# Wide causal mask setup handshake and masked row-maximum reduction in the prompt attention stage

A Trainium2 kernel in raw Bass, reviewed for correctness before it was run.

## The reference

~~~python
import jax, jax.numpy as jnp
from jax import lax
import numpy as np
D_MODEL = 1024
BATCH = 1
SEQ = 2048
DEPTH = 1
DEC_BATCH = 1
DEC_SEQ = 32
PAST_LEN = 2048
CHUNK = 64
CONV_DIM = D_MODEL // 2
CONV_W = 3
N_HEADS = 8
HEAD_DIM = 64
ATT_DIM = N_HEADS * HEAD_DIM
QBLOCK = 128
FORGET_BIAS = 2.0
LN_EPS = 1e-5
ALPHA = (2.0 * DEPTH) ** 0.25
BETA = (8.0 * DEPTH) ** -0.25
IN_COLS = 4 * CONV_DIM + 3 * ATT_DIM + N_HEADS + ATT_DIM + 2 * D_MODEL
kernel_name = "hybrid_shortconv_fox_stream_step"
def _split_points():
    sizes = [CONV_DIM] * 4 + [ATT_DIM] * 3 + [N_HEADS, ATT_DIM]
    pts, acc = [], 0
    for s in sizes:
        acc += s
        pts.append(acc)
    return pts
def _layer_norm(x, g, b):
    xf = x.astype(jnp.float32)
    mu = jnp.mean(xf, axis=-1, keepdims=True)
    var = jnp.mean(jnp.square(xf - mu), axis=-1, keepdims=True)
    y = (xf - mu) * lax.rsqrt(var + LN_EPS) * g.astype(jnp.float32) + b.astype(jnp.float32)
    return y.astype(x.dtype)
def _fox_attention(q, k, v, cq, ck, q_offset):
    b, tq, h, dh = q.shape
    tk = k.shape[1]
    qb = min(QBLOCK, tq)
    nb = tq // qb
    scale = dh ** -0.5
    q_blocks = q.reshape(b, nb, qb, h, dh).swapaxes(0, 1)
    cq_blocks = cq.reshape(b, nb, qb, h).swapaxes(0, 1)
    q_pos = (q_offset + jnp.arange(tq, dtype=jnp.int32)).reshape(nb, qb)
    k_pos = jnp.arange(tk, dtype=jnp.int32)
    ck_t = ck.swapaxes(1, 2)
    def one_block(args):
        qblk, cblk, pblk = args
        logits = jnp.einsum('bqhd,bkhd->bhqk', qblk, k, preferred_element_type=jnp.float32) * scale
        logits = logits + cblk.swapaxes(1, 2)[..., None] - ck_t[:, :, None, :]
        mask = k_pos[None, :] <= pblk[:, None]
        logits = jnp.where(mask, logits, -jnp.inf)
        probs = jax.nn.softmax(logits, axis=-1)
        return jnp.einsum('bhqk,bkhd->bqhd', probs.astype(v.dtype), v)
    out = lax.map(one_block, (q_blocks, cq_blocks, q_pos))
    return out.swapaxes(0, 1).reshape(b, tq, h, dh)
def _trunk_layer(x, w_in, b_f, conv_w, w_proj_a, w_proj_b, w_out, ln_g, ln_b,
                 conv_prev, past_k, past_v, past_logf):
    bsz, t, _ = x.shape
    proj = x @ w_in
    x_a, gate_b, gate_c, z_a, q, k, v, f_logit, z_b, merge = jnp.split(proj, _split_points(), axis=-1)
    u = gate_c * x_a
    if conv_prev is None:
        conv_prev = jnp.zeros((bsz, CONV_W - 1, CONV_DIM), u.dtype)
    full = jnp.concatenate([conv_prev.astype(u.dtype), u], axis=1)
    conv = sum(full[:, i:i + t] * conv_w[i] for i in range(CONV_W))
    y_a = gate_b * conv * jax.nn.silu(z_a)
    new_conv = full[:, -(CONV_W - 1):]
    q = q.reshape(bsz, t, N_HEADS, HEAD_DIM)
    k = k.reshape(bsz, t, N_HEADS, HEAD_DIM)
    v = v.reshape(bsz, t, N_HEADS, HEAD_DIM)
    logf = jax.nn.log_sigmoid(f_logit.astype(jnp.float32) + b_f.astype(jnp.float32))
    if past_k is None:
        c_new = jnp.cumsum(logf, axis=1)
        keys, vals, ck, offset = k, v, c_new, 0
    else:
        c_past = jnp.cumsum(past_logf.astype(jnp.float32), axis=1)
        c_new = c_past[:, -1:] + jnp.cumsum(logf, axis=1)
        keys = jnp.concatenate([past_k.astype(k.dtype), k], axis=1)
        vals = jnp.concatenate([past_v.astype(v.dtype), v], axis=1)
        ck = jnp.concatenate([c_past, c_new], axis=1)
        offset = past_k.shape[1]
    att = _fox_attention(q, keys, vals, c_new, ck, offset).reshape(bsz, t, ATT_DIM)
    y_b = att * jax.nn.silu(z_b)
    g = jax.nn.sigmoid(merge)
    g_a, g_b = g[..., :D_MODEL], g[..., D_MODEL:]
    mixed = g_a * (y_a @ w_proj_a) + g_b * (y_b @ w_proj_b)
    sub = mixed @ w_out
    y = _layer_norm(ALPHA * x + sub, ln_g, ln_b)
    return y, k, v, logf.astype(x.dtype), new_conv
def _run_trunk(x, ln_in_g, ln_in_b, w_in, b_f, conv_w, w_proj_a, w_proj_b, w_out, ln_g, ln_b,
               cache_k=None, cache_v=None, cache_logf=None, state_conv=None):
    h = _layer_norm(x, ln_in_g, ln_in_b)
    ks, vs, lfs, cs = [], [], [], []
    for l in range(DEPTH):
        has_past = cache_k is not None
        h, k, v, lf, cv = _trunk_layer(
            h, w_in[l], b_f[l], conv_w[l], w_proj_a[l], w_proj_b[l], w_out[l], ln_g[l], ln_b[l],
            state_conv[l] if has_past else None,
            cache_k[l] if has_past else None,
            cache_v[l] if has_past else None,
            cache_logf[l] if has_past else None)
        ks.append(k); vs.append(v); lfs.append(lf); cs.append(cv)
    return h, jnp.stack(ks), jnp.stack(vs), jnp.stack(lfs), jnp.stack(cs)
def setup_inputs(seed: int = 0) -> dict:
    key = jax.random.key(seed)
    ks = jax.random.split(key, 18)
    n = jax.random.normal
    f32 = jnp.float32
    return {
        "x_prompt": n(ks[0], (BATCH, SEQ, D_MODEL), f32),
        "x_sample": n(ks[1], (DEC_BATCH, DEC_SEQ, D_MODEL), f32),
        "cache_k": n(ks[2], (DEPTH, DEC_BATCH, PAST_LEN, N_HEADS, HEAD_DIM), f32),
        "cache_v": n(ks[3], (DEPTH, DEC_BATCH, PAST_LEN, N_HEADS, HEAD_DIM), f32),
        "cache_logf": jax.nn.log_sigmoid(FORGET_BIAS + n(ks[4], (DEPTH, DEC_BATCH, PAST_LEN, N_HEADS), f32)),
        "state_conv": n(ks[5], (DEPTH, DEC_BATCH, CONV_W - 1, CONV_DIM), f32),
        "ln_in_g": 1.0 + 0.02 * n(ks[6], (D_MODEL,), f32),
        "ln_in_b": 0.02 * n(ks[7], (D_MODEL,), f32),
        "w_in": n(ks[8], (DEPTH, D_MODEL, IN_COLS), f32) * D_MODEL ** -0.5,
        "b_f": FORGET_BIAS + 0.1 * n(ks[9], (DEPTH, N_HEADS), f32),
        "conv_w": n(ks[10], (DEPTH, CONV_W, CONV_DIM), f32) * CONV_W ** -0.5,
        "w_proj_a": n(ks[11], (DEPTH, CONV_DIM, D_MODEL), f32) * (CONV_DIM ** -0.5 * BETA),
        "w_proj_b": n(ks[12], (DEPTH, ATT_DIM, D_MODEL), f32) * (ATT_DIM ** -0.5 * BETA),
        "w_out": n(ks[13], (DEPTH, D_MODEL, D_MODEL), f32) * (D_MODEL ** -0.5 * BETA),
        "ln_g": 1.0 + 0.02 * n(ks[14], (DEPTH, D_MODEL), f32),
        "ln_b": 0.02 * n(ks[15], (DEPTH, D_MODEL), f32),
    }
def reference(x_prompt, x_sample, cache_k, cache_v, cache_logf, state_conv,
              ln_in_g, ln_in_b, w_in, b_f, conv_w, w_proj_a, w_proj_b, w_out, ln_g, ln_b):
    y_prompt, k_prompt, v_prompt, logf_prompt, conv_prompt = _run_trunk(
        x_prompt, ln_in_g, ln_in_b, w_in, b_f, conv_w, w_proj_a, w_proj_b, w_out, ln_g, ln_b)
    y_sample, k_sample, v_sample, logf_sample, conv_sample = _run_trunk(
        x_sample, ln_in_g, ln_in_b, w_in, b_f, conv_w, w_proj_a, w_proj_b, w_out, ln_g, ln_b,
        cache_k, cache_v, cache_logf, state_conv)
    return (y_prompt, y_sample, k_prompt, v_prompt, logf_prompt, conv_prompt,
            k_sample, v_sample, logf_sample, conv_sample)
_drawn_inputs = setup_inputs
def setup_inputs(seed=0):
    import zlib
    import numpy as np
    out = dict(_drawn_inputs(seed))
    spreads = {}
    factors = {'cache_k': 6.839,
     'cache_v': 5.028,
     'cache_logf': 8.0,
     'state_conv': 4.178,
     'ln_g': 2.875,
     'ln_b': 2.865}
    for name, (base, spread) in spreads.items():
        noise = np.random.default_rng([zlib.crc32(name.encode()), seed]).standard_normal(out[name].shape)
        drawn = base * np.exp(spread * noise) if base else spread * noise
        out[name] = __import__('jax').numpy.asarray(drawn.astype(out[name].dtype))
    for name, factor in factors.items():
        out[name] = (out[name] * factor).astype(out[name].dtype)
    return out
~~~

## The kernel before

This version passed the check below.

Parts that the change does not touch are left out, as marked.

~~~python
from contextlib import ExitStack
import concourse.bass as bass
from concourse import mybir
F32 = mybir.dt.float32
F32R = mybir.dt.float32r
BF16 = mybir.dt.bfloat16
ALU = mybir.AluOpType
ACT = mybir.ActivationFunctionType
AX_X = mybir.AxisListType.X
P = 128
D = 1024
KT = D // P
SEQ = 2048
DEC = 32
PAST = 2048
T = SEQ + DEC
CH = 416
NCH = T // CH
SUB = CH // 4
TAIL = SEQ - (NCH - 1) * CH
H = 8
HD = 64
ATT = H * HD
CONV = 512
CW = 3
NB = SEQ // P
QW = 512
NQ = SEQ // QW
EPS = 1e-5
ALPHA = 2.0 ** 0.25
SCALE = HD ** -0.5
MASKED = -1e30
CKW = SEQ + PAST + DEC
GT = 696
CK = GT // 2
NG = 3
HK = KT // 2
KINDS = [x for j in range(4) for x in (("A1", j), ("KV", j), ("A2", j), ("QZ", j), ("G", 2 * j), ("G", 2 * j + 1))]
PER = len(KINDS)
NSETS = NG * PER
NPRO = 7
MIXED = (1, 3, 4, 6)
LAST_PROMPT = SEQ - 2 * GT
LAST_VALID = T - 2 * GT
NBLK = 6
NORM_AT = (9, 10, 11, 15, 16, 17)
DVE_X0 = (0, 2, 4, 1, 3, 5, 6)
DVE_X = (0, 1, 2, 3, 4, 5, 6)
HIGH_X0 = (0, 2, 3, 4, 1, 5, 6)
HIGH_X = (0, 1, 2, 3, 4, 5, 6)
def build(nc, x_prompt, x_sample, cache_k, cache_v, cache_logf, state_conv, ln_in, w_tiles, w_f, b_f,
# ... lines 52 to 59 left out
    def dram(name, shape):
        return nc.dram_tensor(name, shape, F32, kind="Internal").ap()
# ... lines 62 to 71 left out
    g_out = [nc.alloc_semaphore(name=f"g_out{i}") for i in range(2)]
# ... lines 73 to 79 left out
def tools(nc, ctx, held, tag):
    def sb(name, shape, dt=F32):
        return ctx.enter_context(nc.sbuf_tensor(f"{tag}_{name}", shape, dt))
    def pb(name, shape=(P, 512), dt=F32):
        return ctx.enter_context(nc.psum_tensor(f"{tag}_{name}", list(shape), dt))
    def sem(name):
        held.append(nc.alloc_semaphore(name=f"{tag}_{name}"))
        return held[-1]
    return sb, pb, sem
class Place:
    BASE = 16512
# ... lines 91 to 96 left out
def lead_tensors(nc):
# ... lines 98 to 101 left out
    me.max_in1 = nc.alloc_semaphore(name="at_max_in1")
# ... lines 103 to 120 left out
UNITS = [(i, c) for i in range(NB) for c in range(i // 4 + 1)]
NU = len(UNITS)
LEAD_AT = 2 * PER + 14
LEAD_PER = 5
# ... lines 125 to 155 left out
def front(nc, held, s, g_out, lead, x_prompt, x_sample, ln_in, w_tiles, w_f, b_f, conv_w, cache_logf, state_conv, ident, causal,
          k_prompt, v_prompt, logf_prompt, conv_prompt, k_sample, v_sample, logf_sample, conv_sample):
    with ExitStack() as ctx:
# ... lines 159 to 167 left out
        U = sb("u", [P, GT + 2 * (CW - 1)], 18448)
# ... lines 169 to 238 left out
        BH = slice(CK, GT)
        AH = slice(0, CK)
# ... lines 241 to 654 left out
        def _(act):
# ... lines 656 to 701 left out
            def normalise(n):
                r, b = slice(0, norm_rows(n)), n % 2
                act.wait_ge(coef_done, n + 1)
                act.activation(x_row(n)[r], x_row(n)[r], ACT.Identity, bias=nmr[r, b:b + 1],
                               scale=rstd[r, b:b + 1]).then_inc(xn_done, 1)
            def high_out(n, src):
                act.wait_ge(oh_out[n % 2], oh_before(n))
# ... lines 709 to 751 left out
            for i in range(NSETS + 2):
# ... lines 753 to 817 left out
                if live and i % PER == 4:
                    n = GT if g < NG - 1 else LAST_PROMPT
                    act.wait_ge(summed, g + 1)
                    act.activation(fz[:, 0:n].bitcast(F32R), fcum[:, 0:n], ACT.Copy, scale=-8.0).then_inc(fhi_done, 1)
                    u = uses["logf", g]
                    if g:
# ... lines 824 to 837 left out
                if i == 2 * PER + 10:
                    for half in range(2):
                        act.wait_ge(past_sum, 2 * half + 2)
                        at = slice(half * PAST // 2, (half + 1) * PAST // 2)
                        if half == 0:
                            act.wait_ge(f_done, 2 * NG)
                            act.wait_ge(x_lo, NPRO * NG)
                        act.activation(past_h[half][:, :].bitcast(F32R), past_c[:, at], ACT.Copy, scale=-8.0).then_inc(past_hi, 1)
                if i == 2 * PER + 12:
                    act.wait_ge(summed, NG + 1)
                    tail = slice(LAST_PROMPT, LAST_VALID)
                    act.activation(fz[:, tail].bitcast(F32R), fcum[:, tail], ACT.Copy, scale=-8.0).then_inc(fhi_done, 1)
                if more and made(i + 1, 4):
                    high_w(i + 1, 4)
# ... lines 852 to 862 left out
                if live and i % PER == 2:
                    act.wait_ge(z_done, 2 * g + 2)
                    act.activation(fe, fz, ACT.Abs).then_inc(soft, 1)
                    act.wait_ge(soft, 3 * g + 1)
                    act.activation(fe, fe, ACT.Exp, scale=-1.0).then_inc(soft, 1)
                    act.wait_ge(soft, 3 * g + 2)
                    act.activation(fe, fe, ACT.Ln, bias=1.0).then_inc(soft, 1)
        @block.vector
        def _(dve):
            def stat(n):
# ... lines 873 to 879 left out
                dve.wait_ge(aggr_done, n + 1)
                dve.tensor_scalar(var[r, b:b + 1], mv[r, b, 1:2], EPS, None, ALU.add).then_inc(var_done, 1)
            def coef(n):
                r, b = slice(0, norm_rows(n)), n % 2
# ... lines 884 to 886 left out
            def times_gain(n):
# ... lines 888 to 890 left out
                if n >= NBLK:
                    dve.wait_ge(gained, n + 1)
                    dve.tensor_tensor(x_row(n)[r], x_row(n)[r], shift[r, :], ALU.add).then_inc(h_done, 1)
            def sums_w(i):
                dve.wait_ge(raw_in[i % 2], 32 * (i // 2) + 32)
                dve.wait_ge(*lo_ready(i, 0))
                dve.tensor_tensor(operand(i, 3), operand(i, 0), operand(i, 4), ALU.subtract).then_inc(w_sum, 1)
                dve.tensor_tensor(operand(i, 4), operand(i, 4), operand(i, 5), ALU.add).then_inc(w_sum, 1)
                if i:
                    dve.wait_ge(*lo_ready(i - 1, 1))
# ... lines 901 to 927 left out
            def read_units(us):
                for u in us:
# ... lines 930 to 932 left out
                    dve.wait_ge(unit_done, u + 1)
                    dve.tensor_reduce(piece_max[:, i, c:c + 1], fb[u % 2][:, 0:unit_width(u)], AX_X, ALU.max)\
                       .then_inc(unit_read, 1)
            def whole_max():
                dve.wait_ge(unit_read, NU)
                dve.tensor_reduce(row_max[:, :], piece_max[:, :, :], AX_X, ALU.max).then_inc(maxed, 1)
                dve.wait_ge(maxed, 1)
                dve.tensor_scalar(neg_max[:, 0:NB], row_max[:, :], -1.0, None, ALU.mult).then_inc(maxed, 1)
# ... lines 941 to 944 left out
            def frames(i):
# ... lines 946 to 950 left out
                if g < NG - 1:
                    L = GT
# ... lines 953 to 967 left out
            def taps(i):
                j, r, g = KINDS[i % PER][1], i // 6, i // PER
                L = GT if g < NG - 1 else GT + CW - 1
                for x in range(1, CW):
                    dve.wait_ge(conv_done, 3 * r + x)
                    dve.scalar_tensor_tensor(out=conv[:, 0:L], in0=U[:, x:x + L], scalar=cw[:, j, x:x + 1],
                                             in1=conv[:, 0:L], op0=ALU.mult, op1=ALU.add).then_inc(conv_done, 1)
            def gated(i):
                r, b, g = i // 6, i % 2, i // PER
# ... lines 977 to 1004 left out
            def second_sum(i):
                dve.wait_ge(prod, done(i, 1))
                dve.wait_ge(p1_done, i + 1)
                if i:
                    dve.wait_ge(c12_done, i)
                dve.tensor_tensor(u2[:, :], bank_b[:, 0:CK], p1[:, :], ALU.add).then_inc(u2_done, 1)
            low_x(0, 0)
            low_w(0, 0)
# ... lines 1013 to 1031 left out
            for i in range(NSETS + 2):
# ... lines 1033 to 1056 left out
                if 1 <= i <= NSETS:
                    dve.wait_ge(prod, done(i - 1, 6))
                    dve.wait_ge(c11_done, i)
                    dve.tensor_tensor(res[:, (i - 1) % 2, 0, BH], bank_c[:, 0:CK], u2[:, :], ALU.add).then_inc(c12_done, 1)
                if live and i:
                    second_sum(i)
# ... lines 1063 to 1074 left out
                if live:
                    dve.wait_ge(prod, done(i, 3))
                    if i:
                        dve.wait_ge(c22_done, i)
                    dve.tensor_tensor(u3[:, :], bank_b[:, 0:CK], p1[:, :], ALU.add).then_inc(u3_done, 1)
                read_units(lead_units(i, 3, 4))
                if kind2 == "A2":
# ... lines 1082 to 1089 left out
                if live:
# ... lines 1091 to 1094 left out
                    dve.wait_ge(u3_done, i + 1)
                    dve.tensor_tensor(res[:, b, 1, BH], bank_c[:, 0:CK], u3[:, :], ALU.add).then_inc(c22_done, 1)
                read_units(lead_units(i, 4, 5))
                if i == NSETS - 2:
# ... lines 1099 to 1111 left out
                if live:
                    dve.wait_ge(prod, done(i, 5))
                    dve.tensor_tensor(res[:, b, 1, AH], bank_d[:, 0:CK], u3[:, :], ALU.add).then_inc(c21_done, 1)
                if more and made(i + 1, 1):
                    low_w(i + 1, 1)
# ... lines 1117 to 1133 left out
                if live and i % PER == 1:
                    for c in range(2):
                        at = slice(c * CK, (c + 1) * CK)
                        dve.wait_ge(zl_done, 2 * g + c + 1)
                        dve.scalar_tensor_tensor(out=fz[:, at], in0=fb[c][0:H, 0:CK], scalar=bias[:, :], in1=fcum[:, at],
                                                 op0=ALU.add, op1=ALU.add).then_inc(z_done, 1)
                if live and i % PER == 3:
                    dve.wait_ge(soft, 3 * g + 3)
# ... lines 1142 to 1147 left out
                    dve.tensor_tensor_scan(fcum[:, 0:n], ones[:, 0:1].broadcast_to([H, n]), flf[:, 0:n], last_c[:, :] if g else 0.0,
                                           ALU.mult, ALU.add).then_inc(summed, 1)
                    dve.wait_ge(summed, g + 1)
                    dve.tensor_copy(last_c[:, :], fcum[:, n - 1:n]).then_inc(last_done, 1)
# ... lines 1152 to 1156 left out
                if i in (2 * PER + 8, 2 * PER + 9):
                    for half in range(2):
# ... lines 1159 to 1163 left out
                        dve.tensor_tensor_scan(past_c[:, at], ones[:, 0:1].broadcast_to([H, 512]), past_c[:, at],
                                               past_c[:, q * 512 - 1:q * 512] if q else 0.0, ALU.mult, ALU.add)\
                           .then_inc(past_sum, 1)
                if i == 2 * PER + 11:
                    dve.wait_ge(past_sum, 4)
                    tail = slice(LAST_PROMPT, LAST_VALID)
                    dve.tensor_tensor_scan(fcum[:, tail], ones[:, 0:1].broadcast_to([H, DEC]), flf[:, tail], past_c[:, PAST - 1:PAST],
                                           ALU.mult, ALU.add).then_inc(summed, 1)
                if i == 2 * PER + 13:
                    dve.wait_ge(summed, NG + 1)
# ... lines 1174 to 1183 left out
        def _(pool):
# ... lines 1185 to 1188 left out
            def add_shift(n):
                r = slice(0, norm_rows(n))
                pool.wait_ge(gained, n + 1)
                pool.tensor_tensor(x_row(n)[r], x_row(n)[r], shift[r, :], ALU.add).then_inc(h_done, 1)
            pool.memset(power[:, :], -0.5).then_inc(zeroed, 1)
            pool.memset(rb[:, NBLK - 1, :], 0.0).then_inc(zeroed, 1)
# ... lines 1195 to 1260 left out
def prompt_attention(nc, held, s, g_out, lead, causal):
    st_ = Stage()
    with ExitStack() as ctx:
        _, pb, sem = tools(nc, ctx, held, "at")
        sb = Place(nc, "at")
        HR = HD + 4
# ... lines 1267 to 1269 left out
        RING = 4
# ... lines 1271 to 1297 left out
        unit_read = sem("unit_read")
        mask_turned, mask_made = sem("mask_turned"), sem("mask_made")
        maxed, split, turned, rows_done = sem("maxed"), sem("split"), sem("turned"), sem("rows_done")
        o_read = sem("o_read")
# ... lines 1302 to 1308 left out
        NS = len(steps)
        ends = [steps.index((q, 4 * q + 3)) for q in range(NQ)]
        units = [(i, c) for i in range(NB) for c in range(i // 4 + 1)]
        NU = len(units)
        LEAD = 3
        def step_units(st):
            return range(min(NU, st * 4 // 3), min(NU, (st + 1) * 4 // 3))
        INVERT = 9
        FINISH = {20 + 4 * q + x + x // 2: (q, x) for x in range(3) for q in range(NQ)}
        FINISH_LOW = {st + 5: q for st, (q, x) in FINISH.items() if x == 0}
        TURN = 31
# ... lines 1320 to 1348 left out
        def rcp_load(sp, h):
            sp.wait_ge(rcp_out, 16 * h + 16)
            sp.dma_start(rcp_all[:, :], s["rcps"][h:h + 1, :].broadcast_to([HD, SEQ])).then_inc(rcp_in, 16)
        st_.y_store, st_.sum_store, st_.sums_load, st_.rcp_store, st_.rcp_load = (
            y_store, sum_store, sums_load, rcp_store, rcp_load)
        def sync(sp, sam):
            def load_max(h):
                rows, m = slice(h * HD, (h + 1) * HD), h % 3
                for to, of in ((km[m][0:HD], s["kh"][rows, 0:SEQ]), (qm[m][0:HD], s["qh"][rows, 0:SEQ]),
                               (km[m][HD:HD + 2], s["ck"][:, h:h + 1, 0:SEQ].rearrange("a h t -> a (h t)"))):
                    sp.dma_start(to.bitcast(F32), of).then_inc(max_in[m], 16)
            def load_main(h):
                rows, b = slice(h * HD, (h + 1) * HD), h % 2
                for to, of in ((ks[0:HD, b], s["kh"][rows, 0:SEQ]), (qs[0:HD, b], s["ql"][rows, 0:SEQ]),
                               (ks[HD:P, b], s["kl"][rows, 0:SEQ]), (qs[HD:P, b], s["qh"][rows, 0:SEQ])):
                    sp.dma_start(to.bitcast(F32), of).then_inc(main_in[b], 16)
                for to, of in ((v_hi, s["vh"]), (v_lo, s["vl"])):
                    sp.dma_start(to[:, b, :, 0:HD].bitcast(F32), of[0:SEQ, rows].rearrange("(b p) c -> p b c", p=P))\
                      .then_inc(main_in[b], 16)
            for h in range(H):
                if h == 0:
                    sp.dma_start(mask[:, :], causal).then_inc(const_in, 16)
                if h:
                    sum_store(sp, h - 1, 3)
                    sums_load(sp, h - 1)
                    rcp_store(sp, h - 1)
                    rcp_load(sp, h - 1)
                sp.dma_start(zb[:, h % 2], s["zb"][h * HD:(h + 1) * HD, 0:SEQ]).then_inc(zb_in[h % 2], 16)
                if h + 1 < H:
                    if h:
                        sp.wait_ge(pv_done, NS * h + RING)
                    load_main(h + 1)
                if h + 2 < H:
                    if h == 0:
                        sp.wait_ge(ones_set, 2)
                    load_max(h + 2)
                if h == 1:
                    sam.early_loads(sp)
                if h == H - 1:
                    sam.key_loads(sp)
                sum_store(sp, h, 0)
                sum_store(sp, h, 1)
                if h:
                    y_store(sp, h - 1, 0)
                sum_store(sp, h, 2)
                if h:
                    y_store(sp, h - 1, 1)
                if h + 1 < H:
                    max_rows(sp, h + 1)
                if h:
                    y_store(sp, h - 1, 2)
                    y_store(sp, h - 1, 3)
        def tensor(pe):
            def scores(h, b, st):
                q, kb = steps[st]
                d = max(0, kb - 4 * q)
                keys, cols = slice(kb * P, (kb + 1) * P), slice(d * P, QW)
                asked = slice(q * QW + d * P, (q + 1) * QW)
                if st == 0:
                    if h == 1:
                        pe.wait_ge(ones_set, 4)
                    if h:
                        pe.wait_ge(main_in[b], used(h, 2, 96))
                        pe.wait_ge(m_in[h % 3], used(h, 3, 32))
                pe.wait_ge(lo_done, NS * h + st + 1)
                bank = s_bank[st % RING]
                diagonal = kb >= 4 * q
                pe.matmul(bank[:, cols], ks[:, b, keys], qs[:, b, asked], start=True, stop=False)
                last = pe.matmul(bank[:, cols], km[h % 3][:, keys], qm[h % 3][:, asked], start=False, stop=not diagonal)
                if diagonal:
                    last = pe.matmul(bank[:, d * P:(d + 1) * P], eye_b[:, :], mask_b[:, :], start=False, stop=True)
                last.then_inc(s_done, 1)
            def values(h, b, st):
                q, kb = steps[st]
                d = max(0, kb - 4 * q)
                cols = slice(d * P, QW)
                if kb == 0:
                    pe.wait_ge(o_read, NQ * h + q + 1)
                pe.wait_ge(lo_done, NS * h + st + 1 + RING)
                r = st % RING
                o = o_bank[q % 2][:, cols]
                pe.matmul(o, v_hi[:, b, kb, :], p_hi[:, r, cols], start=(kb == 0), stop=False)
                pe.matmul(o, v_hi[:, b, kb, :], p_lo[:, r, cols], start=False, stop=False)
                pe.matmul(o, v_lo[:, b, kb, :], p_hi[:, r, cols], start=False, stop=(kb == 4 * q + 3))\
                  .then_inc(pv_done, 1)
            def unit(h, b, u, bank):
                i, c = units[u]
                end = min((c + 1) * QW, (i + 1) * P)
                width = end - c * QW
                if u == 0:
                    pe.wait_ge(max_in[h % 3], 48 * (h // 3 + (1 if h % 3 else 0)))
                    if h > 1:
                        pe.wait_ge(rows_done, h - 1)
                pe.wait_ge(unit_read, NU * (h - 1) + u + 1)
                if h == 1 and u == 1:
                    pe.wait_ge(mask_made, 3)
                pe.matmul(bank[:, 0:width], qm[h % 3][0:HD + 2, i * P:(i + 1) * P], km[h % 3][0:HD + 2, c * QW:end],
                          start=True, stop=True).then_inc(unit_done, 1)
            def turn(h):
                pe.wait_ge(split, h)
                pe.transpose(m_bank[0][0:2 * NB, 0:P], neg_max[:, :].bitcast(F32), eye[:, :]).then_inc(turned, 1)
            def head(h, b, more=True, ahead=True):
                for st in range(NS):
                    if st + LEAD < NS:
                        scores(h, b, st + LEAD)
                    elif ahead:
                        scores(h + 1, 1 - b, st + LEAD - NS)
                    if more:
                        for u in step_units(st):
                            unit(h + 1, 1 - b, u, m_bank[u % 2])
                        if st == TURN:
                            turn(h + 1)
                    values(h, b, st)
            pe.matmul(m_bank[1][:, 0:P], mask_b[:, :], eye_b[:, :], start=True, stop=True).then_inc(mask_turned, 1)
            for st in range(LEAD):
                scores(0, 0, st)
            for h in range(H):
                head(h, h % 2, h < H - 1, h < H - 1)
        def upper(act, h, b, q):
            act.wait_ge(y_gated, NQ * h + q + 1)
            if h:
                act.wait_ge(y_out[q], 32 * h)
            act.activation(y_hi[:, q, :], y[0:HD, b, q * QW:(q + 1) * QW], ACT.Copy).then_inc(yh_done, 1)
        st_.upper = upper
        def scalar(act):
            act.sem_inc(lo_done, RING)
            act.sem_inc(pv_done, RING)
            act.sem_inc(unit_read, 2)
            act.sem_inc(o_read, 2)
            def probs(h, st):
                q, kb = steps[st]
                cols = slice(max(0, kb - 4 * q) * P, QW)
                r = st % RING
                act.wait_ge(s_done, NS * h + st + 1)
                act.wait_ge(pv_done, NS * h + st + 1)
                act.activation(p_hi[:, r, cols], s_bank[r][:, cols], ACT.Exp, scale=SCALE)
                act.activation(s_bank[r][:, cols], s_bank[r][:, cols], ACT.Exp, scale=SCALE).then_inc(p_done, 1)
            def copy_rows(h):
                act.wait_ge(turned, h)
                if h > 1:
                    act.wait_ge(m_in[(h - 1) % 3], used(h - 1, 3, 32))
                act.activation(neg_rows[:, :], m_bank[0][0:2 * NB, 0:P], ACT.Copy).then_inc(rows_done, 1)
            for h in range(H):
                for st in range(NS):
                    probs(h, st)
                    if h < H - 1 and st == TURN + 1:
                        copy_rows(h + 1)
                    if st in FINISH and FINISH[st][1] == 2 and h:
                        upper(act, h - 1, 1 - h % 2, FINISH[st][0])
        def invert(dve, h):
            dve.wait_ge(sums_in, 16 * h + 16)
            if h:
                dve.wait_ge(rcp_out, 16 * h)
            dve.reciprocal(rcp[:, :], sums[:, :]).then_inc(rcp_done, 1)
        st_.invert = invert
        def vector(dve, sam):
            def low(h, st):
                q, kb = steps[st]
                cols = slice(max(0, kb - 4 * q) * P, QW)
                r = st % RING
                dve.wait_ge(p_done, NS * h + st + 1)
                dve.tensor_tensor(p_lo[:, r, cols], s_bank[r][:, cols], p_hi[:, r, cols].bitcast(F32), ALU.subtract)\
                   .then_inc(lo_done, 1)
            def unit(h, u, bank):
                i, c = units[u]
                width = min((c + 1) * QW, (i + 1) * P) - c * QW
                dve.wait_ge(unit_done, NU * (h - 1) + u + 1)
                if c < i // 4:
                    dve.tensor_reduce(piece_max[:, i, c:c + 1], bank[:, 0:width], AX_X, ALU.max)\
                       .then_inc(unit_read, 1)
                else:
                    dve.tensor_tensor_reduce(out=bank[:, 0:width], in0=bank[:, 0:width], in1=wide_mask[:, QW - width:QW],
                                             scale=1.0, scalar=MASKED, op0=ALU.add, op1=ALU.max,
                                             accum_out=piece_max[:, i, c:c + 1]).then_inc(unit_read, 1)
            def whole_max(h):
                dve.wait_ge(unit_read, NU * h + 2)
                if h > 1:
                    dve.wait_ge(turned, h - 1)
                dve.tensor_reduce(row_max[:, :], piece_max[:, :, :], AX_X, ALU.max).then_inc(maxed, 1)
                dve.wait_ge(maxed, 2 * h - 1)
                dve.tensor_scalar(neg_max[:, 0:NB], row_max[:, :], -1.0, None, ALU.mult).then_inc(maxed, 1)
                dve.wait_ge(maxed, 2 * h)
                dve.scalar_tensor_tensor(out=neg_max[:, NB:2 * NB], in0=row_max[:, :], scalar=-1.0,
                                         in1=neg_max[:, 0:NB].bitcast(F32), op0=ALU.mult, op1=ALU.subtract)\
                   .then_inc(split, 1)
            def take(h, b, q):
                dve.wait_ge(pv_done, NS * h + ends[q] + 1 + RING)
                if h > 1:
                    dve.wait_ge(yl_done, NQ * (h - 1))
                dve.tensor_copy(y[:, b, q * QW:(q + 1) * QW], o_bank[q % 2][0:HD + 1, :]).then_inc(o_read, 1)
            def head(h, b, more=True):
                for st in range(NS):
                    if st + 1 < NS:
                        low(h, st + 1)
                    elif more or not b:
                        low(h + 1, 0)
                    if more:
                        for u in step_units(st):
                            unit(h + 1, u, m_bank[u % 2])
                            if u == NU - 1:
                                whole_max(h + 1)
                    if st - 2 in ends[:-1]:
                        take(h, b, ends.index(st - 2))
                    if b and st == 1:
                        take(h - 1, 1 - b, NQ - 1)
                    if st == INVERT and h:
                        invert(dve, h - 1)
                if b:
                    take(h, b, NQ - 1)
            dve.memset(wide_mask[:, 0:QW - P], 0.0).then_inc(mask_made, 1)
            dve.wait_ge(mask_turned, 1)
            dve.tensor_copy(wide_mask[:, QW - P:QW], m_bank[1][:, 0:P]).then_inc(mask_made, 1)
            dve.wait_ge(mask_made, 2)
            dve.sem_inc(mask_made, 1)
            low(0, 0)
            for h in range(H):
                if h == 1:
                    dve.wait_ge(const_in, 16)
                    sam.masks(dve)
                head(h, h % 2, h < H - 1)
        def scale(pool, h, b, q):
            if q == 0:
                pool.wait_ge(rcp_in, 16 * h + 16)
                pool.wait_ge(zb_in[b], 16 * (h // 2 + 1))
            at = y[0:HD, b, q * QW:(q + 1) * QW]
            pool.tensor_tensor(at, at, rcp_all[:, q * QW:(q + 1) * QW], ALU.mult).then_inc(y_scaled, 1)
        def gate(pool, h, b, q):
            pool.wait_ge(y_scaled, NQ * h + q + 1)
            at = y[0:HD, b, q * QW:(q + 1) * QW]
            pool.tensor_tensor(at, at, zb[:, b, q * QW:(q + 1) * QW], ALU.mult).then_inc(y_gated, 1)
        def lower(pool, h, b, q):
            pool.wait_ge(yh_done, NQ * h + q + 1)
            pool.tensor_tensor(y_lo[:, q, :], y[0:HD, b, q * QW:(q + 1) * QW], y_hi[:, q, :].bitcast(F32),
                               ALU.subtract).then_inc(yl_done, 1)
        st_.scale, st_.gate, st_.lower = scale, gate, lower
        def gpsimd(pool, sam):
            for t in (km[2], qm[2]):
                pool.memset(t[HD:HR, :].bitcast(F32), 1.0).then_inc(ones_set, 1)
            pool.wait_ge(ones_set, 2)
            pool.memset(v_hi[:, 1, :, HD:P].bitcast(F32), 1.0).then_inc(ones_set, 1)
            pool.memset(v_lo[:, 1, :, HD:P].bitcast(F32), 0.0).then_inc(ones_set, 1)
            for q in g_out:
                pool.wait_ge(q, 32 * 4 * NG)
            sam.clear_queries(pool)
            for h in range(1, H):
                for st in range(NS):
                    if st in FINISH_LOW:
                        lower(pool, h - 1, 1 - h % 2, FINISH_LOW[st])
                    if st in FINISH and FINISH[st][1] < 2:
                        (scale, gate)[FINISH[st][1]](pool, h - 1, 1 - h % 2, FINISH[st][0])
        st_.sync, st_.tensor, st_.scalar, st_.vector, st_.gpsimd = sync, tensor, scalar, vector, gpsimd
    return st_
def sample_attention(nc, held, s, att, cache_k, cache_v, blocks):
    me = Stage()
    with ExitStack() as ctx:
        _, pb, sem = tools(nc, ctx, held, "sa")
        sb = Place(nc, "sa")
        NK = NB + 1
        KEYS = PAST + DEC
        PAIRS = H // 2
        HQ = H * DEC
        PIECE = 4 * P
        NP = PAST // PIECE
        GF = ATT // 2
        WIDE = HQ + 2 * DEC
        NT = NB // 2 + 1
        ND = NB // 2
        k_rows = sb("k_rows", [P, NP, 4, ATT], 0)
        v_rows = sb("v_rows", [P, ND, 2, ATT], 0)
        v_hi = sb("v_hi", [P, NB, ATT], 8192, F32R)
        kT = [[sb("kT_hi0", [P, PAIRS, PIECE], 16384, F32R), sb("kT_lo0", [P, PAIRS, PIECE], 22528, F32R)],
              [sb("kT_hi1", [P, PAIRS, PIECE], 26624, F32R), sb("kT_lo1", [P, PAIRS, PIECE], 28672, F32R)],
              [sb("kN_hi", [P, PAIRS, DEC], 52560, F32R), sb("kN_lo", [P, PAIRS, DEC], 52688, F32R)]]
        p_hi = sb("p_hi", [P, 2, 2 * HQ], 18432, F32R)
        p_lo = sb("p_lo", [P, 2, 2 * HQ], 19456, F32R)
        ck = sb("ck", [2 * H, PAST], 20480, F32R)
        y_rows = sb("y_rows", [P, 2, GF], 24576)
        y = sb("y", [P, PAIRS, DEC], 25088)
        y_hi = sb("y_hi", [P, PAIRS, DEC], 25216, F32R)
        y_lo = sb("y_lo", [P, PAIRS, DEC], 25344, F32R)
        probs = sb("probs", [P, 2, KEYS], 30720)
        v_lo = sb("v_lo", [P, NB, ATT], 34880, F32R)
        vn = [sb("vN_hi", [DEC, ATT], 43072, F32R), sb("vN_lo", [DEC, ATT], 43584, F32R)]
        q_hi = sb("q_hi", [P, PAIRS * WIDE], 49872, F32R)
        q_lo = sb("q_lo", [P, PAIRS * WIDE], 51152, F32R)
        zb = sb("zb", [P, PAIRS, DEC], 52432)
        pick32 = sb("pick32", [2 * H, HQ], 16384)
        pick = sb("pick", [2 * H, HQ], 52816, F32R)
        mask_b = sb("mask_b", [P, 4, DEC], 53072, BF16)
        ckn = sb("ckn", [2 * H, DEC], 53136, F32R)
        small = sb("small", [P, 32], 53168)
        piece_max = small[:, 0:2 * (NP + 1)].rearrange("p (g c) -> p g c", g=2)
        row_max, shift, sums, rcp = (small[:, 10 + 2 * i:12 + 2 * i] for i in range(4))
        last_t = [pb(f"t{i}") for i in (2, 3)]
        s_bank = [pb(f"s{i}") for i in range(2)]
        o_bank = [pb(f"o{i}") for i in range(2)]
        t_bank = [pb(f"t{i}") for i in range(2)] + last_t
        eye, eye_b = att.eye, att.eye_b
        cleared, masked, picked, pick_in, early_in, past_in, vn_in = (
            sem("cleared"), sem("masked"), sem("picked"), sem("pick_in"), sem("early_in"), sem("past_in"), sem("vn_in"))
        k_in = [sem(f"k_in{i}") for i in range(NP)]
        v_in = [sem(f"v_in{i}") for i in range(ND)]
        out = sem("out")
        turned, k_hi_done, k_lo_done, v_hi_done, v_lo_done = (
            sem("turned"), sem("k_hi"), sem("k_lo"), sem("v_hi"), sem("v_lo"))
        scored, copied, piece_maxed, maxed, shifted, exped = (
            sem("scored"), sem("copied"), sem("piece_maxed"), sem("maxed"), sem("shifted"), sem("exped"))
        p_turned, ph_done, pl_done, pv_done, summed, rcp_done = (
            sem("p_turned"), sem("ph"), sem("pl"), sem("pv"), sem("summed"), sem("rcp"))
# ... lines 1658 to 1710 left out
        def gpsimd(pool):
# ... lines 1712 to 1719 left out
            for q in range(NQ):
                att.scale(pool, h, b, q)
            for q in range(NQ):
                att.gate(pool, h, b, q)
# ... lines 1724 to 1731 left out
        def scalar(act, mrg):
# ... lines 1733 to 1738 left out
            def exps(c):
                for g in range(2):
                    act.activation(probs[:, g, piece(c)], probs[:, g, piece(c)], ACT.Exp, scale=SCALE,
                                   bias=shift[:, g:g + 1]).then_inc(exped, 1)
            def upper(n):
# ... lines 1744 to 1785 left out
        def vector(dve, mrg):
            def max_scores(c):
                for g in range(2):
                    keys = piece(c)
                    dve.wait_ge(copied, 2 * c + g + 1)
                    dve.tensor_reduce(piece_max[:, g, c:c + 1], probs[:, g, keys], AX_X, ALU.max)\
                       .then_inc(piece_maxed, 1)
            def lower(n):
# ... lines 1794 to 1811 left out
            dve.wait_ge(piece_maxed, 2 * NP + 2)
            dve.tensor_reduce(row_max, piece_max, AX_X, ALU.max).then_inc(maxed, 1)
            dve.wait_ge(maxed, 1)
            dve.tensor_scalar(shift, row_max, -SCALE, None, ALU.mult).then_inc(shifted, 1)
            for n in range(NT):
# ... lines 1817 to 1819 left out
                if n >= NT - 3 and n < NT - 1:
                    g = n - (NT - 3)
                    dve.wait_ge(exped, 2 * NP + 2)
                    dve.tensor_reduce(sums[:, g:g + 1], probs[:, g, :], AX_X, ALU.add).then_inc(summed, 1)
            dve.wait_ge(summed, 2)
            dve.reciprocal(rcp, sums).then_inc(rcp_done, 1)
# ... lines 1826 to 1931 left out
def merge(nc, held, s, g_out, att, sam, wpa_tiles, wpb_tiles):
    me = Stage()
    with ExitStack() as ctx:
        _, pb, sem = tools(nc, ctx, held, "mg")
        sb = Place(nc, "mg")
        YT = CONV // P
        UNIT = YT * CH
# ... lines 1939 to 1957 left out
        NT = D // P // 4
        IT = 4 * NCH
# ... lines 1960 to 2014 left out
        def vector(dve, out):
            for t in range(NT):
                for n, b in items:
# ... lines 2018 to 2026 left out
                    if c >= 2:
                        dve.wait_ge(m_out[b % 2], 16 * (c // 2))
                    dve.tensor_tensor(mixed[:, b % 2], part[:, b % 2, 0], part[:, b % 2, 1], ALU.add).then_inc(added, 1)
                    if n == NCH - 1 and t + 1 < NT:
                        low_w(dve, t + 1, b)
# ... lines 2032 to 2061 left out
def output_norm(nc, held, s, mrg, w_out, ln_out, y_prompt, y_sample):
    me = Stage()
    with ExitStack() as ctx:
        _, pb, sem = tools(nc, ctx, held, "ln")
        sb = Place(nc, "ln")
        N = NB + 1
# ... lines 2068 to 2093 left out
        LAST = mrg.IT * mrg.NT
# ... lines 2095 to 2191 left out
        def vector(dve):
            def total(t, part, cols, parts):
                b, r = t % 2, slice(0, rows_of(t))
                dve.wait_ge(proj_done, t + part + 1)
                dve.scalar_tensor_tensor(out=y[b][r, cols], in0=h[b][r, cols], scalar=ALPHA, in1=banks[t % 4][r, cols],
                                         op0=ALU.mult, op1=ALU.add).then_inc(summed, 1)
                dve.wait_ge(summed, t + part + 1)
                for half in parts:
                    last = dve.bn_stats(stats[r, b, 6 * half:6 * half + 6], y[b][r, 512 * half:512 * half + 512])
                last.then_inc(stats_done, 1)
            def norm(t, pieces):
# ... lines 2203 to 2205 left out
                dve.wait_ge(aggr_done, t + 1)
                dve.tensor_scalar(var[r, b:b + 1], mv[r, b, 1:2], EPS, None, ALU.add).then_inc(mv_done, 1)
                dve.scalar_tensor_tensor(out=y[b][r], in0=y[b][r], scalar=mv[r, b, 0:1], in1=gain[r, :],
                                         op0=ALU.subtract, op1=ALU.mult).then_inc(gained, 1)
                dve.wait_ge(gained, t + 1)
                dve.wait_ge(rstd_done, t + 1)
                dve.scalar_tensor_tensor(out=y[b][r], in0=y[b][r], scalar=rstd[r, b:b + 1], in1=shift[r, :],
                                         op0=ALU.mult, op1=ALU.add).then_inc(y_done, 1)
            for t in (2, 3):
                low(dve, t)
# ... lines 2216 to 2295 left out
def kernel(**inputs):
# ... lines 2297 to 2308 left out
    feed = dict(
# ... lines 2310 to 2315 left out
        w_out=a["w_out"][0], ln_out=np.stack([a["ln_g"][0], a["ln_b"][0]]),
        ident=np.eye(P, dtype=np.float32), causal=np.tril(np.full((P, P), MASKED, np.float32), -1),
        blocks=np.tile(np.repeat(np.eye(H, dtype=np.float32), DEC, axis=1), (2, 1)),
    )
# ... lines 2320 to 2325 left out
    args = {n: nc.dram_tensor(n, x.shape, mybir.dt.from_np(x.dtype), kind="ExternalInput").ap()
            for n, x in feed.items()}
    args |= {n: nc.dram_tensor(n, x, F32, kind="ExternalOutput").ap() for n, x in shapes.items()}
# ... lines 2329 to 2337 left out
~~~

## The change

The prompt attention stage builds a transposed causal mask once, keeps it in SBUF as `wide_mask`, and adds it while taking row maxima of the diagonal score pieces. The change drops a separate semaphore bump after the mask is built and lets the tensor engine wait directly on the two increments that the mask's memset and copy already carry. It also starts the masked maximum from a value near the most negative fp32 number, so the start value no longer coincides with the mask constant.

~~~diff
--- before.py
+++ after.py
@@ -1440,9 +1440,9 @@
                     if h > 1:
                         pe.wait_ge(rows_done, h - 1)
                 pe.wait_ge(unit_read, NU * (h - 1) + u + 1)
                 if h == 1 and u == 1:
-                    pe.wait_ge(mask_made, 3)
+                    pe.wait_ge(mask_made, 2)
                 pe.matmul(bank[:, 0:width], qm[h % 3][0:HD + 2, i * P:(i + 1) * P], km[h % 3][0:HD + 2, c * QW:end],
                           start=True, stop=True).then_inc(unit_done, 1)
             def turn(h):
                 pe.wait_ge(split, h)
@@ -1517,9 +1517,9 @@
                     dve.tensor_reduce(piece_max[:, i, c:c + 1], bank[:, 0:width], AX_X, ALU.max)\
                        .then_inc(unit_read, 1)
                 else:
                     dve.tensor_tensor_reduce(out=bank[:, 0:width], in0=bank[:, 0:width], in1=wide_mask[:, QW - width:QW],
-                                             scale=1.0, scalar=MASKED, op0=ALU.add, op1=ALU.max,
+                                             scale=1.0, scalar=-3e38, op0=ALU.add, op1=ALU.max,
                                              accum_out=piece_max[:, i, c:c + 1]).then_inc(unit_read, 1)
             def whole_max(h):
                 dve.wait_ge(unit_read, NU * h + 2)
                 if h > 1:
@@ -1558,9 +1558,8 @@
             dve.memset(wide_mask[:, 0:QW - P], 0.0).then_inc(mask_made, 1)
             dve.wait_ge(mask_turned, 1)
             dve.tensor_copy(wide_mask[:, QW - P:QW], m_bank[1][:, 0:P]).then_inc(mask_made, 1)
             dve.wait_ge(mask_made, 2)
-            dve.sem_inc(mask_made, 1)
             low(0, 0)
             for h in range(H):
                 if h == 1:
                     dve.wait_ge(const_in, 16)
~~~

## The check

The check is the build for the chip, then a run in the instruction-level simulator with its race detector on. The run must end, and the outputs must be finite and agree with the reference within bounds. The ways it can end:

A. it passes
B. a data race: two accesses to the same memory (SBUF, PSUM or DRAM) that nothing orders, a PSUM bank conflict among them
C. a semaphore race: a wait that different increments can meet, or an increment or clear that is not ordered with a wait and can change what the wait sees
D. deadlock or hang: instructions wait on each other for ever, whether the build finds the cycle, the simulator stops, or the run times out
E. NaN or inf turns up in an output or on the way
F. wrong values: finite, but they differ from the reference by more than the check allows
G. a read of memory that was never written or still holds another tile's data, or an access out of bounds
H. the build refuses the kernel: no space, an operand or instruction that the hardware rules do not allow, or a check of the builder such as low-precision accumulation
I. the chip stops the program with an error

## The review, before the run

**Count on `mask_made`.** The shown code has two increments left. One is on `dve.memset(wide_mask[:, 0:QW - P], 0.0)`. The other is on `dve.tensor_copy(wide_mask[:, QW - P:QW], m_bank[1][:, 0:P])`. The total is 2, and both remaining waits ask for 2: the vector engine's `dve.wait_ge(mask_made, 2)` and the tensor engine's `pe.wait_ge(mask_made, 2)`. No proper subset of the increments can meet either wait, so the value is unambiguous. No shown wait asks for 3 any more. The semaphore is local to `prompt_attention`; a wait for 3 in an omitted line would hang, but the gaps appear to hold declarations and DMA helpers.

**`m_bank[1]`, the riskiest buffer.** The tensor engine writes it first with the mask transpose and signals `mask_turned`. The vector engine waits for that and copies the bank out. The next tensor write is `unit(1, …, u=1, m_bank[1])`, because `step_units(0)` is {0} and `step_units(1)` is {1}.

Its `unit_read` wait is for 0 + 1 + 1 = 2. The scalar engine's `act.sem_inc(unit_read, 2)` alone meets that, so only `mask_made` protects this write. The increment sits on the `tensor_copy` itself and fires when that copy completes, so value 2 means the bank has been read. The Trainium skill's PSUM page asks for exactly this: the signal on the engine instruction, with a guard per bank. The old third increment came after a wait for 2 and added no ordering that the tensor engine needs.

**`m_bank[0]`.** Unit 0 writes it without this wait. The mask setup never touches that bank, so this is safe and unchanged.

**`wide_mask`.** Only the vector engine writes and reads it. A read after a write on that engine still needs a semaphore, as the Trainium skill's VectorE page on DVE perf modes warns. The wait for 2 stays ahead of `low(0, 0)` and every later `unit`, so both parts have landed before the first `tensor_tensor_reduce`.

**Deadlock.** The setup matmul precedes everything the tensor engine waits for in this stage's body. The vector engine needs only `mask_turned` to reach 2. The tensor engine reaches its wait at head 0, step 1, and the producers do not depend on that point. There is no cycle.

**Later reuse.** For units 2 to 39 and later heads, `unit_read` is asked for `NU * (h - 1) + u + 1` with a head start of 2. A bank is therefore rewritten only after its use two units back was reduced. This is unchanged, and both branches still increment `unit_read` once.

**The start value.** -3e38 is inside fp32 range, whose limit is about 3.4e38. It enters only through `op1=ALU.max`; `op0` is the add of scores and mask, with `scale=1.0`. The sum is a score of ordinary size plus 0 or about -1e30, so nothing overflows.

Every row of a diagonal piece has at least one unmasked key: `causal` is `np.tril(…, -1)`, and its transpose masks only keys after the query. The maximum is therefore a real score, well above both the old and the new start value. `piece_max` gets the same numbers as before, so `row_max`, the split into `neg_max` and the transposed rows do not change.

**Shapes and operands.** Widths are 128, 256, 384 or 512. `wide_mask[:, QW - width:QW]` matches each and puts the triangle in the last 128 columns. One input is PSUM and the other SBUF, as before, so the build sees no new operand kind. The scalar is still an fp32 immediate.

**Least trusted place.** It is the tensor engine's wait before unit 1 of head 1, because it is the sole guard on `m_bank[1]`. The count closes it.

Chances: A 94%, B 1%, C 1%, D 1%, E 0.5%, F 1%, G 0.5%, H 0.5%, I 0.5%.

Forecast: A

## The result

The version passed the check. It also gave the right result on a Trainium2 chip.

## An earlier try

An earlier version of this change produced NaN or inf:

~~~text
NonfiniteError: dt.float32@at_s3_set+384:[[512, 128], [1, 128]]_acted has 300 nonfinite elements, 1.8310546875%
~~~

From that version to this one:

~~~diff
--- before.py
+++ after.py
@@ -1436,25 +1436,19 @@
                 end = min((c + 1) * QW, (i + 1) * P)
                 width = end - c * QW
                 if u == 0:
                     pe.wait_ge(max_in[h % 3], 48 * (h // 3 + (1 if h % 3 else 0)))
                     if h > 1:
                         pe.wait_ge(rows_done, h - 1)
                 pe.wait_ge(unit_read, NU * (h - 1) + u + 1)
                 if h == 1 and u == 1:
                     pe.wait_ge(mask_made, 2)
-                if u == 0:
-                    pe.wait_ge(main_in[b], used(h, 2, 96))
-                if u % 2:
-                    pe.matmul(bank[:, 0:width], qs[HD:P, b, i * P:(i + 1) * P], ks[HD:P, b, c * QW:end],
-                          start=True, stop=True).then_inc(unit_done, 1)
-                else:
-                    pe.matmul(bank[:, 0:width], qm[h % 3][0:HD, i * P:(i + 1) * P], km[h % 3][0:HD, c * QW:end],
+                pe.matmul(bank[:, 0:width], qm[h % 3][0:HD + 2, i * P:(i + 1) * P], km[h % 3][0:HD + 2, c * QW:end],
                           start=True, stop=True).then_inc(unit_done, 1)
             def turn(h):
                 pe.wait_ge(split, h)
                 pe.transpose(m_bank[0][0:2 * NB, 0:P], neg_max[:, :].bitcast(F32), eye[:, :]).then_inc(turned, 1)
             def head(h, b, more=True, ahead=True):
                 for st in range(NS):
                     if st + LEAD < NS:
                         scores(h, b, st + LEAD)
                     elif ahead:
~~~

## Which parts matter

Each of these was run through the same check:

- the change without its part at lines 1444 to 1444 (from `pe.wait_ge(mask_made, 3)`) of the kernel before: deadlocked ("DeadlockException: Deadlock detected! / simulate(): machine quiescent with 52 timeline(s) still parked — deadlock: /   core 0 I-14326: parked on SemWait { wait: SyncWait { sync_type: semaphore, id: 124, ant_name: Some("at_o_read"), wait_mode: sem_ge_imm, wait_value: Some(3), wait_reg: None }, receive_overhead_ns: 0 }")
- the change without its part at lines 1521 to 1521 (from `scale=1.0, scalar=MASKED, op0=ALU.add, op1=ALU.max,`) of the kernel before: passed the check
- the change without its part at lines 1562 to 1562 (from `dve.sem_inc(mask_made, 1)`) of the kernel before: passed the check

## Why

**The count on `mask_made` is right.** The shown code leaves two increments. One is on `dve.memset(wide_mask[:, 0:QW - P], 0.0)` and the other on `dve.tensor_copy(wide_mask[:, QW - P:QW], m_bank[1][:, 0:P])`. The tensor engine's `pe.wait_ge(mask_made, 2)` needs both.

The runs show that two edits form a pair with a safe direction:

- Lowering the wait but keeping `dve.sem_inc(mask_made, 1)` passed, since the total of 3 still meets a wait for 2 and the third increment comes only after `dve.wait_ge(mask_made, 2)`, so it cannot stand in for the memset's or the copy's.
- Dropping the bump but keeping `pe.wait_ge(mask_made, 3)` deadlocked, since only 2 ever arrive.

**What the deadlock message names is further on.** It prints a wait for `at_o_read` to reach 3, one of 52 parked timelines. That is the sync engine's wait in `sum_store(sp, h, 0)` at h = 0; the tensor engine's `pe.wait_ge(o_read, NQ * h + q + 1)` asks for 3 only at h = 0, q = 2, which it has not reached.

`act.sem_inc(o_read, 2)` gives two, and the third must come from a `take` on the vector engine. A `take` needs `pv_done` for all key blocks of a query group. No group is finished before step 0, so the third increment does not come before step 0 of `head`.

Unit 1 sits in trip 1 of `head(0, …)`, because `step_units(1)` is {1}, and it precedes `values` in that trip. The mask wait therefore comes earlier in the tensor engine's code than the `values` that would finish a group. With that engine held there, `values` feeds `pv_done` only for step 0, no `take` passes its wait, and `o_read` stays at 2. The message does not show why this wait was the one printed.

**`m_bank[1]` is guarded twice.** The setup matmul writes it and signals `mask_turned`; the vector engine waits for that and copies the bank out. Unit 1 of head 1 writes it next. Its `unit_read` wait is for 2, which `act.sem_inc(unit_read, 2)` alone meets, so that wait does not keep the matmul behind the copy. `pe.wait_ge(mask_made, 2)` does.

The shown code has a second path. `values` of step 0 comes earlier on the tensor engine and waits for `lo_done` to reach 5. `act.sem_inc(lo_done, RING)` gives four, so `low(0, 0)` must have finished, and `low(0, 0)` follows `dve.wait_ge(mask_made, 2)` on the vector engine. The tensor engine's wait on `mask_made` is the direct guard, not the sole one. No run removed it.

**The mask in SBUF.** The vector engine still waits for `mask_made` to reach 2 before `low(0, 0)`, and so before any reduce reads `wide_mask`.

**The start value is free.** The run with `scalar=MASKED` kept also passed. Each query of a diagonal piece keeps its own key unmasked, so a real score wins against -1e30 or -3e38.

**What the maximum is taken over is not free.** The earlier try gave even units only rows `0:HD`, and odd units `qs[HD:P]` with `ks[HD:P]`. By `load_main` those are `qh` and `kl`, a correction product, not the scores. Both forms leave out the two rows loaded from `s["ck"]`, the forget term scaled by -8. The diff restores `0:HD + 2` on both operands.

The message names `at_s3` from column 384, which is 3 × P, over 128 columns. That matches a diagonal step with d = 3 in `probs`, where `ACT.Exp` reads the bank. A maximum without the forget term is too small for late keys, so the exponent can overflow.

**Not settled.** No run separates the missing `ck` rows from the wrong product in odd units, or from the extra `main_in` wait that the same diff removes. The definition of `steps` is left out, so the head and step of the message are not fixed.

## On a chip

The version also gave the right result on a Trainium2 chip, so the usual gap is closed for that run. What one run leaves open is timing: by the Trainium skill's page on VectorE perf modes, a same-engine read after a write can be stale without a semaphore, and by its PSUM page colliding accesses to one bank and quadrant raise an error. The kept `dve.wait_ge(mask_made, 2)` and the increment on the copy address these for the mask setup.

## The review in hindsight

The forecast was right. The deciding step was counting the increments of `mask_made` that remain: two, which is what both remaining waits ask for. The review also saw rightly that the `unit_read` wait of unit 1 is for 2 and is met by `act.sem_inc(unit_read, 2)` alone.

The runs bear out two further claims. The review said the start value would not change `piece_max`; the run with `MASKED` kept passed. It said the third increment added no ordering the tensor engine needs; keeping it passed and removing it passed, provided the wait was lowered. It also said that a remaining wait for 3 would hang, and the run that kept that wait did.

One step went too far: "so only `mask_made` protects this write". The tensor engine has by then waited in `values` of step 0 for `lo_done` to reach 5, which needs `low(0, 0)`, and that follows `dve.wait_ge(mask_made, 2)`. The slip errs on the safe side and does not touch the forecast. The earlier try failed in operands that the printed change does not touch, so the review had no reason to discuss them.

## What to carry to other kernels

When a semaphore increment is removed, recount the total, adjust every wait that counted on it in the same change, and check which ordering each lowered count still gives; here lowering the wait alone passed, while removing the increment alone deadlocked. A deadlock message may print a wait on another engine that only follows from the real one, so trace what increments its semaphore before blaming it. Check that the first write to a reused PSUM bank is ordered behind the last reader, since a head start on the ring's semaphore can leave that semaphore's wait without force on the first pass. Before calling one wait the only guard, follow the other semaphores that the engine has already waited for.
